# Two-layer encoder with grouped-query and differential attention and a gated FFN

A Trainium2 kernel in raw Bass, and a series of changes to it. Each change is traced through the code, then its result is given.

Each of two layers normalises six 128-row tiles, projects them, runs eight head pairs of attention (0 to 3 grouped-query, 4 to 7 differential) and then a gated FFN. PE forms the projections, scores and FFN products from high and low float32r parts, and the products with the values from fp16 and bf16 parts; ACT writes the high parts and exponentials, DVE the low parts, row maxima and map combinations, and Pool the inverse RMS values and the low parts of q and k. In a differential pair, PE transposes the combined map, multiplies it by the values into `BANK_O`, ACT squares the result into `headsq` with row sums in `oss`, Pool turns those into `orstd`, and ACT writes the normalised rows into `mix`. Every engine runs its own instruction stream. They are ordered by semaphores wrapped in `Signal`, whose `at(l, k)` gives the count that means event k of layer l has happened.

## The inputs

The reference program's inputs, by name, type and shape:

~~~text
x_prompt: float32 [1, 256, 1024]
x_sample: float32 [1, 512, 1024]
w_in: float32 [2, 1024, 2304]
w_out: float32 [2, 1024, 1024]
attn_norm: float32 [2, 1024]
gqa_q_norm: float32 [2, 64]
gqa_k_norm: float32 [2, 64]
diff_lambda_q1: float32 [2, 64]
diff_lambda_k1: float32 [2, 64]
diff_lambda_q2: float32 [2, 64]
diff_lambda_k2: float32 [2, 64]
diff_sub_norm: float32 [2, 128]
ffn_norm: float32 [2, 1024]
w_gate_up: float32 [2, 1024, 5632]
w_down: float32 [2, 2816, 1024]
final_norm: float32 [1024]
~~~

## The kernel

This version passes the check below. Parts that the changes do not touch are left out, as marked.

~~~python
import concourse.bass as bass
from concourse import mybir
from contextlib import ExitStack
F32 = mybir.dt.float32
F32R = mybir.dt.float32r
BF16 = mybir.dt.bfloat16
F16 = mybir.dt.float16
ALU = mybir.AluOpType
ACT = mybir.ActivationFunctionType
AX = mybir.AxisListType
P = 128
D = 1024
KT = D // P
T_PROMPT, T_SAMPLE = 2, 4
T = T_PROMPT + T_SAMPLE
TOK = T * P
HALF_TOK = TOK // 2
L = 2
HD = 64
GQA_Q, GQA_KV, DIFF_QK, DIFF_V = 512, 128, 512, 512
FF = 2816
FT = FF // P
EPS, SUB_EPS = 1e-6, 1e-5
PAIRS = 8
COLS = 512
PROJ = [(512, 256, 4, 2), (0, 512, 2, 8), (768, 512, 2, 8), (1280, 512, 2, 8), (1792, 512, 2, 0)]
G_KV, G_Q, G_DQ, G_DK, G_DV = range(5)
FIRST_BLOCK = [8, 0, 4, 10]
N_BLOCKS = [2, 4, 4, 4]
FF_GROUPS = [8, 8, 6]
CHUNKS_IN = sum(KT // k for _, _, k, _ in PROJ)
CHUNKS_OUT = 2 * KT // 2
FFN_BASE = [CHUNKS_IN + CHUNKS_OUT + sum(3 * f for f in FF_GROUPS[:q]) for q in range(3)]
CHUNKS = CHUNKS_IN + CHUNKS_OUT + 3 * FT
RAW = 2
SPLIT = 2
assert CHUNKS % RAW == 0
P_SCALE = 2.0 ** 14
MAP_SCALE = 2.0 ** 5
def seq_of(t):
    return (0, T_PROMPT * P, t) if t < T_PROMPT else (T_PROMPT * P, T_SAMPLE * P, t - T_PROMPT)
def build(nc, x_prompt, x_sample, w_in, w_out, gqa_q_norm, gqa_k_norm, lam_vectors, sub_gains, gains, w_gate_up, w_down, ident_c, rope_c, laminit_c, y_prompt, y_sample):
    ctx = ExitStack()
    with ctx:
        def sb(name, shape, dt=F32, where=ctx):
            return where.enter_context(nc.sbuf_tensor(name, shape, dt))
        class Signal:
            def __init__(self, name, per, credit=0):
                self.sem = ctx.enter_context(nc.semaphore(name))
                self.per, self.credit = per, credit
            def at(self, l, k):
                return l * self.per + (self.credit + 1 + k)
        x = sb("x", [P, T, D])
        hT_hi = sb("hT_hi", [P, KT, TOK], F32R)
        hT_lo = sb("hT_lo", [P, KT, TOK], F32R)
        w_raw = [sb(f"w_raw{s}", [P, 1024]) for s in range(RAW)]
        w_hi = [sb(f"w_hi{s}", [P, 1024], F32R) for s in range(SPLIT)]
        w_lo = [sb(f"w_lo{s}", [P, 1024], F32R) for s in range(SPLIT)]
        stage = sb("stage", [P, T, COLS])
        h_row = stage[:, :, :].rearrange("p (s a) c -> p s (a c)", a=2)
        prob = stage[:, 0:4, :].rearrange("p (b h) c -> p b h c", h=2)
        probT = stage[:, 4:6, :].bitcast(F16).rearrange("p h (s k q) -> p h s k q", s=2, q=P)
        gain = sb("gain", [P, D])
        ident = sb("ident", [P, P])
        rope = sb("rope", [P, 4, 4, HD])
        rope_g = sb("rope_g", [P, 4, 4, HD])
        qk_gain = sb("qk_gain", [P, 2, L, HD])
        lam_in = stage[:, 5, :].rearrange("p (i l d) -> p i l d", i=4, l=L)
        lam_prod = stage[:, 4, 0:2 * L * HD].rearrange("p (s l d) -> p s l d", s=2, l=L)
        lam_sum = sb("lam_sum", [P, 2, L])
        lam_exp = sb("lam_exp", [P, 2, L])
# ... lines 72 to 74 left out
        neg_lam = sb("neg_lam", [P, 1])
        map_scale = sb("map_scale", [P, 1])
        eps_root = sb("eps_root", [P, 1])
        sub_all = sb("sub_all", [P, L])
# ... lines 79 to 86 left out
        neg_half = sb("neg_half", [P, 8])
        eps_col = sb("eps_col", [P, 8])
        neg_max = sb("neg_max", [P, 2, 2])
        row_sum = sb("row_sum", [P, T, 2])
        inv_sum = sb("inv_sum", [P, T, 2])
        ratio = sb("ratio", [P, T])
        eps_row = sb("eps_row", [P, T])
        oss = sb("oss", [P, T])
        oms = sb("oms", [P, T])
        orstd = sb("orstd", [P, T])
        xn = sb("xn", [P, COLS])
        with ExitStack() as attn:
            qkT = sb("qkT", [P, 14, TOK], F32, attn)
            v = [sb(f"v{i}", [P, T, 640], BF16, attn) for i in range(3)]
            q_hi = sb("q_hi", [P, TOK], F32R, attn)
            q_lo = sb("q_lo", [P, TOK], F32R, attn)
            k_hi = sb("k_hi", [P, TOK], F32R, attn)
            k_lo = sb("k_lo", [P, TOK], F32R, attn)
            mix = sb("mix", [P, T, P], F32, attn)
        with ExitStack() as ffn:
            actT_hi = sb("actT_hi", [P, max(FF_GROUPS), TOK], F32R, ffn)
            actT_lo = sb("actT_lo", [P, max(FF_GROUPS), TOK], F32R, ffn)
            silu = sb("silu", [P, 2, 2, HALF_TOK], F32, ffn)
        v_rest_kv = [headsq[:, P:2 * P], headsq[:, 2 * P:3 * P]]
        v_rest_dv = [headsq[:, :], xn[:, :]]
        junk = [headsq[:, :].bitcast(BF16), xn[:, :].bitcast(BF16)]
        rope_t = mix[:, 0:4, :].rearrange("p a b -> p (a b)")
        bank = ctx.enter_context(nc.psum_tensor("bank", [P, 8, 512], F32))
        BANK_T = 6
        BANK_PT, BANK_O = 4, 6
        BANK_M = 7
        const_loaded = Signal("const_loaded", 0)
        lam_loaded = Signal("lam_loaded", 0)
        laminit_loaded = Signal("laminit_loaded", 0)
        ident_loaded = Signal("ident_loaded", 0)
        x_loaded = [Signal(f"x_loaded{t}", 0) for t in range(T)]
        gain_loaded = Signal("gain_loaded", 2)
        w_loaded = [Signal(f"w_loaded{s}", CHUNKS // RAW) for s in range(RAW)]
        w_hi_done = Signal("w_hi_done", CHUNKS)
        w_lo_done = Signal("w_lo_done", CHUNKS, credit=RAW)
        w_used = Signal("w_used", CHUNKS - 2 * FT - 13, credit=1)
        setup = Signal("setup", 0)
        half_set = Signal("half_set", 0)
        lam_exp_done = Signal("lam_exp_done", 0)
        x_added = Signal("x_added", 48, credit=T)
        ss_done = Signal("ss_done", 2 * T)
        ms_done = Signal("ms_done", 2 * T)
        rstd_done = Signal("rstd_done", 2 * T)
        h_ready = Signal("h_ready", 2 * T)
        h_tr = Signal("h_tr", 4 * T)
        hT_hi_done = Signal("hT_hi_done", 4 * T)
        hT_lo_done = Signal("hT_lo_done", 4 * T)
        layer_consts = Signal("layer_consts", 1)
        proj_done = Signal("proj_done", 5 * T)
        headsq_done = Signal("headsq_done", 2 * T)
        hss_done = Signal("hss_done", 2 * T)
        hms_done = Signal("hms_done", 2 * T)
        hrstd_done = Signal("hrstd_done", 2 * T)
        scaled = Signal("scaled", 2 * T)
        copied = Signal("copied", 2 * T)
# ... lines 147 to 183 left out
        USED = {-2: (w_used, -1), -1: (down_done, -1)}
# ... lines 185 to 206 left out
        def spread(ap, axis, n):
            shape = list(ap.shape)
            return ap.unsqueeze(axis).broadcast_to(shape[:axis] + [n] + shape[axis:])
        def one(ap):
            return ap.rearrange("p o c -> p (o c)")
        def at(i, n=1):
            return bass.ds(i, n)
        PARTS = (slice(0, T_PROMPT * P), slice(T_PROMPT * P, TOK))
        win = w_in.rearrange("l (k p) c -> l p k c", p=P)
        wout = w_out.rearrange("l (k p) c -> l p k c", p=P)
        wgu = w_gate_up.rearrange("l (k p) c -> l p k c", p=P)
        wdn = w_down.rearrange("l (k p) c -> l p k c", p=P)
        def load_x(engine, t):
            src = x_prompt[0, t * P:(t + 1) * P, :] if t < T_PROMPT else \
                x_sample[0, (t - T_PROMPT) * P:(t - T_PROMPT + 1) * P, :]
            engine.dma_start(x[:, t, :], src).then_inc(x_loaded[t].sem, 16)
        def row(ap):
            return ap.partition_broadcast(P)
        @block.sync
        def _(sp):
            load_x(sp, 0)
            sp.dma_start(ident[:, :], ident_c).then_inc(ident_loaded.sem, 16)
            sp.dma_start(laminit[:, :, :], laminit_c).then_inc(laminit_loaded.sem, 16)
            load_x(sp, 1)
            def load(l, last, slot, src, k, cols):
                if last is not None:
                    sp.wait_ge(w_lo_done.sem, w_lo_done.at(l, last))
                sp.dma_start(w_raw[slot][:, :].rearrange("p (k c) -> p k c", k=k),
                             src.rearrange("l p k c -> (l p) k c")).then_inc(w_loaded[slot].sem, 16)
# ... lines 236 to 259 left out
            for t in range(T):
                dst = y_prompt[0, t * P:(t + 1) * P, :] if t < T_PROMPT else \
                    y_sample[0, (t - T_PROMPT) * P:(t - T_PROMPT + 1) * P, :]
                sp.wait_ge(h_ready.sem, h_ready.at(L, t))
                sp.dma_start(dst, h_row[:, t % 3, :]).then_inc(y_stored[t % 3].sem, 16)
# ... lines 265 to 267 left out
        def _(pool):
            pool.dma_start(gain[:, :], row(gains[0, :])).then_inc(gain_loaded.sem, 16)
            for i, src in enumerate((gqa_q_norm, gqa_k_norm)):
                pool.dma_start(qk_gain[:, i, :, :].rearrange("p l d -> p (l d)"),
                               row(src.rearrange("l d -> (l d)"))).then_inc(const_loaded.sem, 16)
            pool.dma_start(sub_all[:, :], sub_gains).then_inc(const_loaded.sem, 16)
            pool.dma_start(rope[:, :, :, :], rope_c).then_inc(const_loaded.sem, 16)
            pool.memset(neg_half[:, :], -0.5).then_inc(half_set.sem, 1)
            pool.memset(eps_col[:, :], EPS).then_inc(half_set.sem, 1)
            def inverse_rms(l, e, sums, sums_ready, mean, mean_ready, out, out_ready, eps, used, used_event):
                if used is not None:
                    pool.wait_ge(used.sem, used.at(l, used_event))
                pool.wait_ge(sums_ready.sem, sums_ready.at(l, e))
                pool.tensor_tensor(mean, sums, eps, ALU.add).then_inc(mean_ready.sem, 1)
                pool.wait_ge(mean_ready.sem, mean_ready.at(l, e))
                pool.tensor_tensor(out, mean, neg_half[:, 0:out.shape[1]], ALU.pow).then_inc(out_ready.sem, 1)
            def norm(l, m):
                for t in range(T):
                    e = m * T + t
                    c = slice(t, t + 1)
                    inverse_rms(l, e, ss[:, c], ss_done, ms[:, c], ms_done, rstd[:, c], rstd_done, eps_col[:, 0:1],
                                None, None)
            def split_low(l, p, part, i, b):
                cols = PARTS[part]
                hi, lo = ((q_hi, q_lo), (k_hi, k_lo))[i]
                pool.wait_ge(qk_hi_done.sem, qk_hi_done.at(l, p * 4 + (2 * part + i)))
                pool.tensor_tensor(lo[:, cols], one(qkT[:, at(b), cols]), hi[:, cols].bitcast(F32),
                                   ALU.subtract).then_inc(qk_split.sem, 1)
            def head_rms(l, p, t):
                c = slice(t, t + 1)
                inverse_rms(l, (p - 4) * T + t, oss[:, c], oss_done, oms[:, c], oms_done, orstd[:, c], orstd_done,
                            eps_row[:, c], None, None)
            pool.wait_ge(half_set.sem, 2)
            with pool.Fori(0, L) as l:
                norm(l, 0)
                pool.wait_ge(h_ready.sem, h_ready.at(l, T - 1))
                pool.dma_start(gain[:, :], row(gains[at(l * 2 + 1), :].rearrange("o c -> (o c)"))).then_inc(gain_loaded.sem, 16)
                for g in range(2):
                    heads = PROJ[g][3]
                    for t in range(T):
                        e = g * T + t
                        b = t % 2
                        inverse_rms(l, e, hss[:, b, 0:heads], hss_done, hms[:, b, 0:heads], hms_done,
                                    hrstd[:, b, 0:heads], hrstd_done, eps_col[:, 0:heads],
                                    scaled if e >= 2 else None, e - 2)
                for part in range(2):
                    split_low(l, 0, part, 0, 0)
                    split_low(l, 0, part, 1, 8)
                with pool.Fori(0, 2) as kv:
                    with pool.Fori(0, 2) as r:
                        for part in range(2):
                            split_low(l, kv * 2 + r + 1, part, 0, kv * 2 + r + 1)
                            split_low(l, kv * 2 + r + 1, part, 1, kv + r + 8)
                with pool.Fori(4, 7) as p:
                    for t in range(T):
                        head_rms(l, p, t)
                        if t == 0:
                            split_low(l, p + 1, 0, 0, p + 1)
                            split_low(l, p + 1, 0, 1, p + 7)
                        if t in (1, 2):
                            split_low(l, p + 1, 1, t - 1, p + 1 + 6 * (t - 1))
                for t in range(T):
                    head_rms(l, 7, t)
                norm(l, 1)
                pool.wait_ge(h_ready.sem, h_ready.at(l, 2 * T - 1))
                pool.dma_start(gain[:, :], row(gains[at(l * 2 + 2), :].rearrange("o c -> (o c)"))).then_inc(gain_loaded.sem, 16)
            norm(L, 0)
        @block.scalar
        def _(act):
            def high(l, n0, turn, used, event):
                act.wait_ge(w_loaded[n0 % RAW].sem, (l * (CHUNKS // RAW) + (turn + 1)) * 16)
                act.wait_ge(used.sem, used.at(l, event))
                act.activation(w_hi[n0 % SPLIT][:, :], w_raw[n0 % RAW][:, :], ACT.Copy).then_inc(w_hi_done.sem, 1)
            def high_at(l, n):
                high(l, n, n // RAW, *USED[n - SPLIT])
            act.dma_start(lam_in[:, :, :, :].rearrange("p i l d -> p (i l d)"),
                          row(lam_vectors.rearrange("i l d -> (i l d)"))).then_inc(lam_loaded.sem, 16)
            for t in range(2, T):
                load_x(act, t)
            act.wait_ge(setup.sem, 2)
            act.activation(lam_exp[:, :, :], lam_sum[:, :, :], ACT.Exp).then_inc(lam_exp_done.sem, 1)
            def row_squares(l, m, t):
                act.wait_ge(x_added.sem, x_added.at(l, (-T if m == 0 else T) + t))
                act.wait_ge(x_loaded[t].sem, 16)
                if t >= 2:
                    act.wait_ge(ss_done.sem, ss_done.at(l, m * T + t - 2))
                act.activation(junk[t % 2], x[:, t, :], ACT.Square, scale=D ** -0.5,
                               accum_out=ss[:, t:t + 1]).then_inc(ss_done.sem, 1)
            def transposed_high(l, m, t):
                for b in range(2):
                    e = 2 * (m * T + t) + b
                    act.wait_ge(h_tr.sem, h_tr.at(l, e))
                    act.activation(hT_hi[:, 4 * b:4 * b + 4, t * P:(t + 1) * P],
                                   bank[:, BANK_T + b, :].rearrange("p (k q) -> p k q", q=P),
                                   ACT.Copy).then_inc(hT_hi_done.sem, 1)
            def early_squares(l, m):
                for t in range(3):
                    row_squares(l, m, t)
            def norm(l, m, chunk):
                for t in range(T):
                    transposed_high(l, m, t)
                    if t + 3 < T:
                        row_squares(l, m, t + 3)
                    if t == 1:
                        high_at(l, chunk)
            def copy_qkT(l, g, t):
                e = g * T + t
                act.wait_ge(rot_tr.sem, rot_tr.at(l, e))
                nb, b0 = N_BLOCKS[g], FIRST_BLOCK[g]
                act.activation(qkT[:, b0:b0 + nb, t * P:(t + 1) * P],
                               bank[:, BANK_T + t % 2, 0:nb * P].rearrange("p (k q) -> p k q", q=P), ACT.Copy,
                               scale=HD ** -0.5 if g in (G_Q, G_DQ) else 1.0).then_inc(qkT_done.sem, 1)
            def head_squares(l, g, t):
                e = g * T + t
                heads = PROJ[g][3]
                if e:
                    act.wait_ge(hss_done.sem, hss_done.at(l, e - 1))
                act.activation(headsq[:, 0:heads * HD], bank[:, t, 0:heads * HD],
                               ACT.Square, scale=HD ** -0.5).then_inc(headsq_done.sem, 1)
            def second_part(l, g, t):
                act.wait_ge(v_rest.sem, v_rest.at(l, t if g == G_KV else T + t))
                out, rest = (v[1][:, t, 0:P], v_rest_kv) if g == G_KV else (v[1][:, t, P:P + DIFF_V], v_rest_dv)
                act.activation(out, rest[t % 2], ACT.Copy).then_inc(v1_done.sem, 1)
            def read_projection(l, g):
                for t in range(T + 1):
# ... lines 393 to 396 left out
                    if t < T and g == G_DV:
                        act.activation(v[0][:, t, P:P + DIFF_V], bank[:, t, :], ACT.Copy).then_inc(v0_done.sem, 1)
                    if t < T and g in (G_KV, G_Q):
                        head_squares(l, g, t)
# ... lines 401 to 404 left out
            def exp(l, e, t, h):
                S = seq_of(t)[1]
                b = t % 2
                act.wait_ge(max_done.sem, max_done.at(l, e * 2 + h))
                act.activation(prob[:, b, h, 0:S], bank[:, 2 * b + h, 0:S], ACT.Exp, bias=neg_max[:, b, h:h + 1],
                               accum_out=row_sum[:, t, h:h + 1]).then_inc(exp_done.sem, 1)
            def split_high(part, dst, b):
                cols = PARTS[part]
                act.activation(dst[:, cols], one(qkT[:, at(b), cols]), ACT.Copy).then_inc(qk_hi_done.sem, 1)
            def mixT_high(l, p, part, gqa):
                t0, n = (0, 2) if part == 0 else (2, 4)
                act.wait_ge(mix_tr.sem, mix_tr.at(l, p * 2 + part))
                act.activation(one(hT_hi[:, at(p), t0 * P:(t0 + n) * P]), bank[:, BANK_M, 0:n * P],
                               ACT.Copy, scale=1.0 if gqa else sub_gain[:, :]).then_inc(mixT_hi_done.sem, 1)
            def probT_high(l, e, t, h, b, scale):
                nk = seq_of(t)[1] // P
                act.wait_ge(pT_tr[h].sem, pT_tr[h].at(l, e))
                act.activation(probT[:, b, 0, 0:nk, :],
                               bank[:, BANK_PT + b, 0:nk * P].rearrange("p (k q) -> p k q", q=P), ACT.Copy,
                               scale=scale).then_inc(pT_hi[h].sem, 1)
            def gqa_pair(l, p, following):
                e0 = p * T
                for t in range(T):
                    probT_high(l, e0 + t, t, 0, 0, P_SCALE)
                    if t:
                        exp(l, e0 + (t + 1), (t + 1) % T, 1)
                    probT_high(l, e0 + t, t, 1, 1, P_SCALE)
                    exp(l, e0 + (t + 2), (t + 2) % T, 0)
                    if t == 2:
                        mixT_high(l, p, 0, True)
                    if t in (2, 4):
                        split_high(t // 2 - 1, q_hi, following[0])
                        split_high(t // 2 - 1, k_hi, following[1])
                exp(l, e0 + (T + 1), 1, 1)
                mixT_high(l, p, 1, True)
            def squares(l, p, t):
                act.wait_ge(o_done.sem, o_done.at(l, p * T + t))
                b = t % 2
                act.activation(headsq[:, b * P:(b + 1) * P], bank[:, BANK_O + b, 0:P], ACT.Square,
                               scale=1 / 8, accum_out=oss[:, t:t + 1]).then_inc(oss_done.sem, 1)
            def normed(l, p, t):
                act.wait_ge(orstd_done.sem, orstd_done.at(l, (p - 4) * T + t))
                act.activation(mix[:, t, :], bank[:, BANK_O + t % 2, 0:P], ACT.Copy,
                               scale=orstd[:, t:t + 1]).then_inc(mix_diff.sem, 1)
            def diff_pair(l, p, following):
                e0 = p * T
                for t in range(T):
                    if t >= 2:
                        squares(l, p, t - 2)
                    if following and t == 4:
                        split_high(1, k_hi, following[1])
                    act.wait_ge(exp_done.sem, exp_done.at(l, (e0 + t) * 2))
                    act.activation(eps_row[:, t:t + 1], row_sum[:, t, 0:1], ACT.Square, scale=eps_root[:, :])
                    probT_high(l, e0 + t, t, 0, t % 2, map_scale[:, :])
                    if t >= 2:
                        normed(l, p, t - 2)
                    if t + 2 < T or following:
                        for h in range(2):
                            exp(l, e0 + (t + 2), (t + 2) % T, h)
                    if following and t == 2:
                        split_high(0, q_hi, following[0])
                        split_high(0, k_hi, following[1])
                    if t == 3:
                        mixT_high(l, p, 0, False)
                        if following:
                            split_high(1, q_hi, following[0])
                squares(l, p, T - 2)
                squares(l, p, T - 1)
                normed(l, p, T - 2)
                normed(l, p, T - 1)
                mixT_high(l, p, 1, False)
            early_squares(0, 0)
            with act.Fori(0, L) as l:
                high_at(l, 0)
                norm(l, 0, 1)
                n = 0
                for g, (_, _, k, _) in enumerate(PROJ):
                    for c in range(KT // k):
                        if g == G_KV and c == 0:
                            high_at(l, 2)
                            n += 1
                            continue
                        if g and c == 2:
                            for t in range(T):
                                copy_qkT(l, g - 1, t)
                        if g == G_DV and c == 1:
                            act.wait_ge(qkT_done.sem, qkT_done.at(l, 2 * T - 1))
                            for part in range(2):
                                split_high(part, q_hi, 0)
                                split_high(part, k_hi, 8)
                        if c == KT // k - 1:
                            read_projection(l, g)
                        if n + 1 < CHUNKS_IN:
                            high_at(l, n + 2)
                        n += 1
                for t in range(2):
# ... lines 501 to 539 left out
        def _(dve):
            def low(l, n0, n):
                dve.wait_ge(w_hi_done.sem, w_hi_done.at(l, n))
                dve.tensor_tensor(w_lo[n0 % SPLIT][:, :], w_raw[n0 % RAW][:, :], w_hi[n0 % SPLIT][:, :].bitcast(F32),
                                  ALU.subtract).then_inc(w_lo_done.sem, 1)
            def normed_row(l, m, t, free, free_value):
                dve.wait_ge(rstd_done.sem, rstd_done.at(l, m * T + t))
                if free is not None:
                    dve.wait_ge(free.sem, free_value)
                dve.scalar_tensor_tensor(h_row[:, t % 3, :], x[:, t, :], rstd[:, t:t + 1], gain[:, :], ALU.mult,
                                         ALU.mult).then_inc(h_ready.sem, 1)
            def late_row(l, m, t):
                normed_row(l, m, t, h_tr, h_tr.at(l, 2 * (m * T + t - 3) + 1))
            def transposed_low(l, m, t):
                for b in range(2):
                    e = 2 * (m * T + t) + b
                    dve.wait_ge(hT_hi_done.sem, hT_hi_done.at(l, e))
                    dst = (slice(None), slice(4 * b, 4 * b + 4), slice(t * P, (t + 1) * P))
                    dve.tensor_tensor(hT_lo[dst], bank[:, BANK_T + b, :].rearrange("p (k q) -> p k q", q=P),
                                      hT_hi[dst].bitcast(F32), ALU.subtract).then_inc(hT_lo_done.sem, 1)
# ... lines 560 to 567 left out
            def value_place(g, t):
                if g == G_KV:
                    return slice(0, P), bank[:, t, P:2 * P], v_rest_kv[t % 2]
                return slice(P, P + DIFF_V), bank[:, t, :], v_rest_dv[t % 2]
            def value_rest(l, g, t):
                e = t if g == G_KV else T + t
                cols, src, rest = value_place(g, t)
                dve.wait_ge(v0_done.sem, v0_done.at(l, e))
                if e >= 2:
                    dve.wait_ge(v2_done.sem, v2_done.at(l, e - 2))
                dve.tensor_tensor(rest, src, v[0][:, t, cols], ALU.subtract).then_inc(v_rest.sem, 1)
            def third_part(l, g, t):
                e = t if g == G_KV else T + t
                cols, _, rest = value_place(g, t)
                dve.wait_ge(v1_done.sem, v1_done.at(l, e))
                dve.tensor_tensor(v[2][:, t, cols], rest, v[1][:, t, cols], ALU.subtract).then_inc(v2_done.sem, 1)
            def head_sums(l, g, t):
                e = g * T + t
                heads = PROJ[g][3]
                dve.wait_ge(headsq_done.sem, headsq_done.at(l, e))
                dve.tensor_reduce(hss[:, t % 2, 0:heads], headsq[:, 0:heads * HD].rearrange("p (h d) -> p h d", d=HD),
                                  AX.X, ALU.add).then_inc(hss_done.sem, 1)
# ... lines 590 to 610 left out
            def rotate(l, g, t):
# ... lines 612 to 614 left out
                W = heads * HD
# ... lines 616 to 643 left out
            def row_max(l, e, t, h):
                S = seq_of(t)[1]
                b = t % 2
                dve.wait_ge(scores_done.sem, scores_done.at(l, e * 2 + h))
                dve.tensor_reduce(neg_max[:, b, h:h + 1], bank[:, 2 * b + h, 0:S], AX.X, ALU.max,
                                  negate=True).then_inc(max_done.sem, 1)
            def inverse_sums(l, e, t):
                dve.wait_ge(exp_done.sem, exp_done.at(l, e * 2 + 1))
                dve.reciprocal(inv_sum[:, t, :], row_sum[:, t, :]).then_inc(inv_done.sem, 1)
            def combine(l, p, t):
                S = seq_of(t)[1]
                b = t % 2
                e = (p - 4) * T + t
                inverse_sums(l, p * T + t, t)
                dve.wait_ge(inv_done.sem, inv_done.at(l, p * T + t))
                dve.scalar_tensor_tensor(ratio[:, t:t + 1], row_sum[:, t, 0:1], neg_lam[:, :], inv_sum[:, t, 1:2],
                                         ALU.mult, ALU.mult).then_inc(ratio_done.sem, 1)
                dve.wait_ge(ratio_done.sem, ratio_done.at(l, e))
                dve.scalar_tensor_tensor(prob[:, b, 0, 0:S], prob[:, b, 1, 0:S], ratio[:, t:t + 1],
                                         prob[:, b, 0, 0:S], ALU.mult, ALU.add).then_inc(p_comb.sem, 1)
            def probT_low(l, e, t, h, b, scale):
                nk = seq_of(t)[1] // P
                dve.wait_ge(pT_hi[h].sem, pT_hi[h].at(l, e))
                dve.scalar_tensor_tensor(probT[:, b, 1, 0:nk, :],
                                         bank[:, BANK_PT + b, 0:nk * P].rearrange("p (k q) -> p k q", q=P), scale,
                                         probT[:, b, 0, 0:nk, :], ALU.mult, ALU.subtract).then_inc(pT_lo[h].sem, 1)
            def mixT_low(l, p, part, gqa):
                t0, n = (0, 2) if part == 0 else (2, 4)
                dve.wait_ge(mixT_hi_done.sem, mixT_hi_done.at(l, p * 2 + part))
                dst, hi = one(hT_lo[:, at(p), t0 * P:(t0 + n) * P]), one(hT_hi[:, at(p), t0 * P:(t0 + n) * P]).bitcast(F32)
                if gqa:
                    i = dve.tensor_tensor(dst, bank[:, BANK_M, 0:n * P], hi, ALU.subtract)
                else:
                    i = dve.scalar_tensor_tensor(dst, bank[:, BANK_M, 0:n * P], sub_gain[:, :], hi, ALU.mult, ALU.subtract)
                i.then_inc(mixT_lo_done.sem, 1)
            def take_product(l, e, t):
                dve.wait_ge(o_done.sem, o_done.at(l, e))
                dve.scalar_tensor_tensor(mix[:, t, :].rearrange("p (h d) -> p h d", d=HD),
                                         bank[:, BANK_O + t % 2, 0:P].rearrange("p (h d) -> p h d", d=HD),
                                         1 / P_SCALE, spread(inv_sum[:, t, :], 2, HD), ALU.mult,
                                         ALU.mult).then_inc(mix_gqa.sem, 1)
            def next_maxima(l, e):
                for h in range(2):
                    row_max(l, e, 2, h)
            def gqa_pair(l, p):
                e0 = p * T
                for t in range(T):
                    if t >= 3:
                        row_max(l, e0 + (t + 1), (t + 1) % T, 1)
                    probT_low(l, e0 + t, t, 0, 0, P_SCALE)
                    inverse_sums(l, e0 + t, t)
                    if t >= 2 and t < T - 1:
                        row_max(l, e0 + (t + 2), (t + 2) % T, 0)
                    if t:
                        take_product(l, e0 + (t - 1), t - 1)
                    probT_low(l, e0 + t, t, 1, 1, P_SCALE)
                    if t == 0:
                        for h in range(2):
                            row_max(l, e0 + 3, 3, h)
                    if t == 2:
                        mixT_low(l, p, 0, True)
                for h in range(2):
                    row_max(l, e0 + (T + 1), 1, h)
                take_product(l, e0 + (T - 1), T - 1)
                next_maxima(l, e0 + (T + 2))
                mixT_low(l, p, 1, True)
            def diff_pair(l, p, following):
                e0 = p * T
                for t in range(T):
                    if t + 1 < T:
                        combine(l, p, t + 1)
                    if t and (t + 2 < T or (following and t < T - 1)):
                        for h in range(2):
                            row_max(l, e0 + (t + 2), (t + 2) % T, h)
                    probT_low(l, e0 + t, t, 0, t % 2, map_scale[:, :])
                    if t == 3:
                        mixT_low(l, p, 0, False)
                if following:
                    for h in range(2):
                        row_max(l, e0 + (T + 1), 1, h)
                    combine(l, p + 1, 0)
                    next_maxima(l, e0 + (T + 2))
                mixT_low(l, p, 1, False)
            def layer_constants(l):
                dve.wait_ge(const_loaded.sem, 16 * 4)
                dve.tensor_copy(neg_lam[:, :], lam_dif[:, at(l)])
                dve.tensor_scalar(map_scale[:, :], lam_s[:, 1, at(l)], MAP_SCALE, None, ALU.mult)
                dve.tensor_scalar(eps_root[:, :], lam_s[:, 1, at(l)], MAP_SCALE * (2 * SUB_EPS) ** 0.5, None, ALU.mult)
                dve.tensor_tensor(sub_gain[:, :], sub_all[:, at(l)], laminit[:, 1, at(l)], ALU.mult)
                for i in range(2):
                    g = one(qk_gain[:, i, at(l), :])
                    dve.tensor_tensor(rope_g[:, 2 * i, :, :], rope[:, 2, :, :], spread(g, 1, 4), ALU.mult)
                    for a in range(2):
                        def part(ap, which):
                            return ap.rearrange("p t (r a d) -> p t r a d", r=2, a=2)[:, :, :, which, :]
                        gs = g.rearrange("p (r a d) -> p r a d", r=2, a=2)[:, :, 1 - a, :]
                        last = dve.tensor_tensor(part(rope_g[:, 2 * i + 1, :, :], a), part(rope[:, 3, :, :], a),
                                                 spread(gs, 1, 4), ALU.mult)
                last.then_inc(layer_consts.sem, 1)
                dve.wait_ge(layer_consts.sem, layer_consts.at(l, 0))
            def add_to_x(l, done, ed, t, c):
                dve.wait_ge(done.sem, done.at(l, ed))
                xs = x[:, t, c * COLS:(c + 1) * COLS]
                dve.tensor_tensor(xs, xs, bank[:, t, :], ALU.add).then_inc(x_added.sem, 1)
# ... lines 748 to 777 left out
            with dve.Fori(0, L) as l:
# ... lines 779 to 812 left out
                with dve.Fori(4, 7) as p:
                    diff_pair(l, p, True)
                diff_pair(l, 7, False)
                for c in range(2):
                    for kk in range(0, KT, 2):
# ... lines 818 to 866 left out
        def _(pe):
            def mm3(out, a_hi, a_lo, b_hi, b_lo, first, last):
                pe.matmul(out, a_hi, b_hi, start=first, stop=False)
                pe.matmul(out, a_hi, b_lo, start=False, stop=False)
                return pe.matmul(out, a_lo, b_hi, start=False, stop=last)
            def chunk(n0, k):
                s = n0 % SPLIT
                return (w_hi[s][:, :].rearrange("p (k c) -> p k c", k=k),
                        w_lo[s][:, :].rearrange("p (k c) -> p k c", k=k))
# ... lines 876 to 885 left out
            def rows_product(l, t, n0, k, kt0, cols, srcT, first, last):
# ... lines 887 to 891 left out
                return i
            def scores(l, e, t, h, split=None, first=False):
                k0, S, _ = seq_of(t)
                b = t % 2
# ... lines 896 to 899 left out
                rows = slice(h * HD, (h + 1) * HD)
                mm3(bank[:, 2 * b + h, 0:S], q_hi[rows, t * P:(t + 1) * P], q_lo[rows, t * P:(t + 1) * P],
                    k_hi[rows, k0:k0 + S], k_lo[rows, k0:k0 + S], True, True).then_inc(scores_done.sem, 1)
            def transpose_mix(l, p, part, gqa):
# ... lines 904 to 908 left out
                for t in range(n):
                    last = pe.transpose(bank[:, BANK_M, t * P:(t + 1) * P], mix[:, t0 + t, :], ident[:, :])
                last.then_inc(mix_tr.sem, 1)
            def transpose_prob(t, h, b):
                for k in range(seq_of(t)[1] // P):
                    last = pe.transpose(bank[:, BANK_PT + b, k * P:(k + 1) * P],
                                        prob[:, t % 2, h, k * P:(k + 1) * P], ident[:, :])
                last.then_inc(pT_tr[h].sem, 1)
# ... lines 917 to 923 left out
            def gqa_transpose(l, e, t, h):
                pe.wait_ge(exp_done.sem, exp_done.at(l, e * 2 + h))
                transpose_prob(t, h, h)
            def bank_free_of_mix(l, p, t):
                if t in (1, 3):
                    pe.wait_ge(mixT_lo_done.sem, mixT_lo_done.at(l, p * 2 + (t // 2 - 1)))
            def gqa_product(l, p, t, h, vcol):
                e = p * T + t
                if h == 0:
                    pe.wait_ge(mix_gqa.sem, mix_gqa.at(l, e - 2))
                    bank_free_of_mix(l, p, t)
                pe.wait_ge(pT_lo[h].sem, pT_lo[h].at(l, e))
                last = product(t, bank[:, BANK_O + t % 2, h * HD:(h + 1) * HD], h, vcol, HD)
                if h:
                    last.then_inc(o_done.sem, 1)
# ... lines 939 to 968 left out
            def diff_transpose(l, p, t):
                pe.wait_ge(p_comb.sem, p_comb.at(l, (p - 4) * T + t))
                transpose_prob(t, 0, t % 2)
            def diff_product(l, p, t, vcol):
                e = (p - 4) * T + t
                pe.wait_ge(mix_diff.sem, mix_diff.at(l, e - 2))
                bank_free_of_mix(l, p, t)
                pe.wait_ge(pT_lo[0].sem, pT_lo[0].at(l, p * T + t))
                product(t, bank[:, BANK_O + t % 2, 0:P], t % 2, vcol, P).then_inc(o_done.sem, 1)
            def diff_pair(l, p, following, vcol):
                e0 = p * T
                pe.wait_ge(v2_done.sem, v2_done.at(l, 2 * T - 1))
                for t in range(T - 1):
                    if t and (t + 2 < T or following):
                        for h in range(2):
                            scores(l, e0 + (t + 2), (t + 2) % T, h, p * 2 + 2 if t == 4 and h == 0 else None)
                    diff_transpose(l, p, t)
                    if t:
                        diff_product(l, p, t - 1, vcol)
                    if t == 3:
                        transpose_mix(l, p, 0, False)
                diff_transpose(l, p, T - 1)
                if following:
                    scores(l, e0 + (T + 1), 1, 0)
                    scores(l, e0 + (T + 1), 1, 1)
                diff_product(l, p, T - 2, vcol)
                diff_product(l, p, T - 1, vcol)
                if following:
                    scores(l, e0 + (T + 2), 2, 0, p * 2 + 3)
                    scores(l, e0 + (T + 2), 2, 1)
                transpose_mix(l, p, 1, False)
            hT = (hT_hi, hT_lo)
            actT = (actT_hi, actT_lo)
            pe.wait_ge(ident_loaded.sem, 16)
            with pe.Fori(0, L) as l:
# ... lines 1004 to 1053 left out
                with pe.Fori(4, 7) as p:
                    diff_pair(l, p, True, p * P - 3 * P)
                diff_pair(l, 7, False, 4 * P)
                pe.wait_ge(mixT_lo_done.sem, mixT_lo_done.at(l, 2 * PAIRS - 1))
                for c in range(2):
# ... lines 1059 to 1091 left out
                pe.wait_ge(act_ready.sem, act_ready.at(l, -2))
                gate_up(FFN_BASE[0], gate_done, 0, 0, 0, (0,), False, {3: 3, 7: 4})
                gate_up(FFN_BASE[0] + 1, up_done, 1, 0, 0, (0,), False, {3: 5})
                pe.wait_ge(hT_lo_done.sem, hT_lo_done.at(l, 4 * T - 1))
                gate_up(FFN_BASE[0], gate_done, 0, 0, 0, (1,), True)
# ... lines 1097 to 1121 left out
_INS = ["x_prompt", "x_sample", "w_in", "w_out", "gqa_q_norm", "gqa_k_norm", "lam_vectors", "sub_gains", "gains", "w_gate_up", "w_down"]
_OUTS = [(1, T_PROMPT * P, D), (1, T_SAMPLE * P, D)]
# ... lines 1124 to 1127 left out
    def angles(pos, dim):
        inv = f(10000.0) ** (-np.arange(0, dim, 2, dtype=f) / f(dim))
        ang = pos.astype(f)[:, None] * inv[None, :].astype(f)
        return np.cos(ang).astype(f), np.sin(ang).astype(f)
# ... lines 1132 to 1141 left out
def kernel(**inputs):
# ... lines 1143 to 1146 left out
    per_layer = _np.stack([_np.asarray(inputs["attn_norm"]), _np.asarray(inputs["ffn_norm"])], axis=1)
    inputs["gains"] = _np.concatenate([per_layer.reshape(2 * L, D), _np.asarray(inputs["final_norm"])[None]], axis=0)
    inputs["lam_vectors"] = _np.stack([_np.asarray(inputs[f"diff_lambda_{n}"]) for n in ("q1", "k1", "q2", "k2")])
    inputs["sub_gains"] = _np.asarray(inputs["diff_sub_norm"]).T
    nc = _bacc.Bacc("TRN2", target_bir_lowering=False, num_devices=1)
    arrays, args = {}, []
    for name, a in [(n, inputs[n]) for n in _INS] + list(_shape_constants().items()):
        a = _np.ascontiguousarray(a)
        arrays[f"in_{name}_dram"] = a
        args.append(nc.dram_tensor(f"in_{name}_dram", a.shape, _mybir.dt.from_np(a.dtype), kind="ExternalInput").ap())
    for i, shape in enumerate(_OUTS):
        args.append(nc.dram_tensor(f"out_{i}_dram", shape, _mybir.dt.float32, kind="ExternalOutput").ap())
    build(nc, *args)
    r = _run(nc, [arrays], core_ids=[0])
    return tuple(r.results[0][f"out_{i}_dram"] for i in range(len(_OUTS)))
~~~

## The check

Each version is built for the chip and then run in the instruction-level simulator with its race detector on. The run must end, and the outputs must be finite and agree with the reference within bounds. A version can fail by a data race (a PSUM bank conflict among them), a semaphore race, a deadlock, NaN or inf, wrong values, a read of memory that it has not written, or a refusal by the build. The simulator fills memory that was never written with NaN and refuses most reads of bytes that still belong to an earlier tile.

## Change 1, to the kernel above

This one passes the check and is taken as given; some later changes start from it.

~~~diff
--- before.py
+++ after.py
@@ -321,11 +321,9 @@
                 with pool.Fori(4, 7) as p:
                     for t in range(T):
                         head_rms(l, p, t)
-                        if t == 0:
-                            split_low(l, p + 1, 0, 0, p + 1)
-                            split_low(l, p + 1, 0, 1, p + 7)
                         if t in (1, 2):
-                            split_low(l, p + 1, 1, t - 1, p + 1 + 6 * (t - 1))
+                            split_low(l, p + 1, t - 1, 0, p + 1)
+                            split_low(l, p + 1, t - 1, 1, p + 7)
                 for t in range(T):
                     head_rms(l, 7, t)
                 norm(l, 1)
~~~

## Change 2, on top of change 1

~~~diff
--- before.py
+++ after.py
@@ -454,19 +454,20 @@
                     act.wait_ge(exp_done.sem, exp_done.at(l, (e0 + t) * 2))
                     act.activation(eps_row[:, t:t + 1], row_sum[:, t, 0:1], ACT.Square, scale=eps_root[:, :])
                     probT_high(l, e0 + t, t, 0, t % 2, map_scale[:, :])
-                    if t >= 2:
-                        normed(l, p, t - 2)
+                    if t == T - 1:
+                        squares(l, p, t - 1)
                     if t + 2 < T or following:
                         for h in range(2):
                             exp(l, e0 + (t + 2), (t + 2) % T, h)
+                    if 1 <= t < T - 1:
+                        squares(l, p, t - 1)
+                    if t == 3:
+                        mixT_high(l, p, 0, False)
                     if following and t == 2:
                         split_high(0, q_hi, following[0])
                         split_high(0, k_hi, following[1])
-                    if t == 3:
-                        mixT_high(l, p, 0, False)
-                        if following:
-                            split_high(1, q_hi, following[0])
-                squares(l, p, T - 2)
+                    if following and t == 3:
+                        split_high(1, q_hi, following[0])
                 squares(l, p, T - 1)
                 normed(l, p, T - 2)
                 normed(l, p, T - 1)
@@ -708,12 +709,15 @@
             def diff_pair(l, p, following):
                 e0 = p * T
                 for t in range(T):
+                    if t == 0:
+                        probT_low(l, e0, 0, 0, 0, map_scale[:, :])
                     if t + 1 < T:
                         combine(l, p, t + 1)
                     if t and (t + 2 < T or (following and t < T - 1)):
                         for h in range(2):
                             row_max(l, e0 + (t + 2), (t + 2) % T, h)
-                    probT_low(l, e0 + t, t, 0, t % 2, map_scale[:, :])
+                    if t:
+                        probT_low(l, e0 + t, t, 0, t % 2, map_scale[:, :])
                     if t == 3:
                         mixT_low(l, p, 0, False)
                 if following:
~~~

In `diff_pair`, ACT drops the in-loop `normed` call, adds `squares` of tile `t - 1` and places the `mixT_high` lines earlier, while DVE runs the first `probT_low` before `combine`. Two things are to be checked: whether `mix_diff` reaches each count that `diff_product` waits for while ACT is in the loop, and whether `oss_done` rises exactly once per tile, in tile order.

`normed` is the call that raises `mix_diff`, and its two remaining calls per pair stand after ACT's loop. `diff_product` of tile 2 waits for `mix_diff.at(l, e - 2)`, tile 0's event. ACT's iteration 3 runs `squares` of tile 2, which waits for the `o_done` of that product, so ACT would wait for PE and PE for a `normed` that ACT has not reached. That circle closes only in iteration 3.

Iteration 1 ends with `squares(l, p, t - 1)`, which is tile 0. Iteration 2 opens with `squares(l, p, t - 2)`, tile 0 again, with nothing between. A pair makes ten calls for six tiles, and `oss_done` rises twice for tile 0.

Both calls wait for the same `o_done` event and write `headsq[:, 0:P]` and `oss[:, 0:1]`. No wait covers the first call's `oss_done`. The Trainium skill's page "ScalarE: Activation LUTs" states that back-to-back ACTIVATEs overlap, so issue order does not finish the first write. The second write to `headsq` races with the first, one iteration before the circle. Their bytes are equal, so on a chip this overlap alone would do no harm to `headsq`.

Verdict: it fails with a data race.

Result: the version failed with a data race.

~~~text
RaceCondition: Single-core race (core 0)
WRITE(headsq) without proper synchronization with prior op WRITE(headsq) which is Activation instruction #253, but this WRITE is only synchronized with Activation instructions through #248.
Prior Instruction I-1886 : ACT Activation wait:S[o_done]>=R[Activation_tmp_1837] out=[dt.float32@headsq_set:[[512, 128], [1, 128]], dt.float32@oss_set:[[6, 128], [1, 1]]] in=[dt.float32@bank_set+3072:[[4096, 128], [1, 128]], 0, 0.125, 0] func=ActivationFunctionType.Square  update:S[oss_done]++1
Current Instruction I-1888 : ACT Activation wait:S[o_done]>=R[Activation_tmp_1837] out=[dt.float32@headsq_set:[[512, 128], [1, 128]], dt.float32@oss_set:[[6, 128], [1, 1]]] in=[dt.float32@bank_set+3072:[[4096, 128], [1, 128]], 0, 0.125, 0] func=ActivationFunctionType.Square  update:S[oss_done]++1
~~~

## Change 3, on top of change 1

This one passes the check and is taken as given; a later change starts from it.

~~~diff
--- before.py
+++ after.py
@@ -448,25 +448,26 @@
                 e0 = p * T
                 for t in range(T):
                     if t >= 2:
-                        squares(l, p, t - 2)
+                        normed(l, p, t - 2)
                     if following and t == 4:
                         split_high(1, k_hi, following[1])
                     act.wait_ge(exp_done.sem, exp_done.at(l, (e0 + t) * 2))
                     act.activation(eps_row[:, t:t + 1], row_sum[:, t, 0:1], ACT.Square, scale=eps_root[:, :])
                     probT_high(l, e0 + t, t, 0, t % 2, map_scale[:, :])
-                    if t >= 2:
-                        normed(l, p, t - 2)
+                    if t == T - 1:
+                        squares(l, p, t - 1)
                     if t + 2 < T or following:
                         for h in range(2):
                             exp(l, e0 + (t + 2), (t + 2) % T, h)
+                    if 1 <= t < T - 1:
+                        squares(l, p, t - 1)
+                    if t == 3:
+                        mixT_high(l, p, 0, False)
                     if following and t == 2:
                         split_high(0, q_hi, following[0])
                         split_high(0, k_hi, following[1])
-                    if t == 3:
-                        mixT_high(l, p, 0, False)
-                        if following:
-                            split_high(1, q_hi, following[0])
-                squares(l, p, T - 2)
+                    if following and t == 3:
+                        split_high(1, q_hi, following[0])
                 squares(l, p, T - 1)
                 normed(l, p, T - 2)
                 normed(l, p, T - 1)
@@ -708,12 +709,15 @@
             def diff_pair(l, p, following):
                 e0 = p * T
                 for t in range(T):
+                    if t == 0:
+                        probT_low(l, e0, 0, 0, 0, map_scale[:, :])
                     if t + 1 < T:
                         combine(l, p, t + 1)
                     if t and (t + 2 < T or (following and t < T - 1)):
                         for h in range(2):
                             row_max(l, e0 + (t + 2), (t + 2) % T, h)
-                    probT_low(l, e0 + t, t, 0, t % 2, map_scale[:, :])
+                    if t:
+                        probT_low(l, e0 + t, t, 0, t % 2, map_scale[:, :])
                     if t == 3:
                         mixT_low(l, p, 0, False)
                 if following:
~~~

## Change 4, on top of change 3

~~~diff
--- before.py
+++ after.py
@@ -321,9 +321,11 @@
                 with pool.Fori(4, 7) as p:
                     for t in range(T):
                         head_rms(l, p, t)
+                        if t == 0:
+                            split_low(l, p + 1, 0, 0, p + 1)
+                            split_low(l, p + 1, 0, 1, p + 7)
                         if t in (1, 2):
-                            split_low(l, p + 1, t - 1, 0, p + 1)
-                            split_low(l, p + 1, t - 1, 1, p + 7)
+                            split_low(l, p + 1, 1, t - 1, p + 1 + 6 * (t - 1))
                 for t in range(T):
                     head_rms(l, 7, t)
                 norm(l, 1)
~~~

In Pool's differential loop, the part 0 `split_low` calls return to after `head_rms` of tile 0, and the two part 1 calls are divided between tiles 1 and 2. Two things are to be checked: whether each `qk_hi_done` wait on Pool can be met before ACT's `normed` needs a later `orstd_done`, and whether `qk_split` counts the halves in the order that `scores` expects.

ACT raises `qk_hi_done` for part 0 q and k at the end of iteration 2, for part 1 q at the end of iteration 3, and for part 1 k in iteration 4 just after `normed` of tile 2. Pool's order becomes `head_rms` 0, both part 0 halves, `head_rms` 1, part 1 q, `head_rms` 2, part 1 k, `head_rms` 3.

`normed` of tile 1 tops iteration 3 and needs `head_rms` 1, which stands behind halves raised in iteration 2. `normed` of tile 2 tops iteration 4 and needs `head_rms` 2, behind part 1 q from iteration 3. `normed` of tile 3 tops iteration 5, and part 1 k came in iteration 4. The sums arrive in time too: `squares` of tiles 1, 2 and 3 sit in iterations 2, 3 and 4. No wait that Pool passes ahead of a `head_rms` needs an ACT instruction behind the `normed` that awaits that `head_rms`.

At t = 1 the call is part 1 with i = 0 and block p + 1; at t = 2 it is i = 1 and block p + 7. `qk_split` therefore rises as part 0 q, k, then part 1 q, k. That matches `p * 2 + 2` for part 0 and then `p * 2 + 3` for part 1.

Verdict: it passes the check.

Result: the version passed the check.

## Change 5, on top of change 1

~~~diff
--- before.py
+++ after.py
@@ -708,12 +708,15 @@
             def diff_pair(l, p, following):
                 e0 = p * T
                 for t in range(T):
+                    if t == 0:
+                        probT_low(l, e0, 0, 0, 0, map_scale[:, :])
                     if t + 1 < T:
                         combine(l, p, t + 1)
                     if t and (t + 2 < T or (following and t < T - 1)):
                         for h in range(2):
                             row_max(l, e0 + (t + 2), (t + 2) % T, h)
-                    probT_low(l, e0 + t, t, 0, t % 2, map_scale[:, :])
+                    if t:
+                        probT_low(l, e0 + t, t, 0, t % 2, map_scale[:, :])
                     if t == 3:
                         mixT_low(l, p, 0, False)
                 if following:
~~~

In DVE's `diff_pair`, `probT_low` for tile 0 now runs before `combine` of tile 1, and the other tiles keep their order. Two things are to be checked: whether the `pT_hi[0]` wait for tile 0 can be met without the `p_comb` increment that `combine` of tile 1 makes, and whether `pT_lo[0]` still rises once per tile, in the order `diff_product` counts.

`probT_low` of tile 0 waits for `pT_hi[0]`, raised by ACT's `probT_high` of tile 0, which waits for PE's `diff_transpose(l, p, 0)`. That transpose waits for event `(p - 4) * T` of `p_comb`, tile 0's own. For p above 4 it comes from `combine(l, p + 1, 0)` near the end of the preceding pair on DVE. For p = 4, `combine` of tile 1 raises `ratio_done` and then waits for its event 1 on the same engine, which can be met only if tile 0's `combine` is already behind it. Before `probT_high`, ACT's iteration 0 waits only for tile 0's `exp_done`. None of this needs `combine` of tile 1, so DVE gets past the wait and then runs that `combine`.

The first call runs at t = 0, and the second stands under `if t:` for tiles 1 to 5. That makes six increments of `pT_lo[0]` per pair, in tile order. `diff_product` waits for `pT_lo[0].at(l, p * T + t)`, one event per tile. `combine` of tile t + 1 still follows `probT_low` of tile t - 1, so `p_comb` still comes after the last read of the `BANK_PT` bank that the next transpose overwrites.

Verdict: it passes the check.

Result: the version passed the check.
